# A change to a kernel

A Trainium2 kernel in raw Bass. Each change is traced through the code before it is run; then its result is given, and at the end why.

## The inputs

From the reference program:

~~~python
D_MODEL = 2048
BATCH = 1
SEQ = 1024
DEPTH = 1
CHUNK = 64
Q_BLOCK = 128
N_MIXERS = 4
BRANCH = D_MODEL
EPS = 1e-6
NEG_INF = -1e30
DIFF_V_DIM = 256
DIFF_HEADS = BRANCH // DIFF_V_DIM
DIFF_QK_DIM = DIFF_V_DIM // 2
BAND_HEAD_DIM = 64
BAND_HEADS = BRANCH // BAND_HEAD_DIM
BAND_PAST_CHUNKS = 8
BAND_PAST = BAND_PAST_CHUNKS * CHUNK
BAND_LEN = BAND_PAST + CHUNK
REL_CLIP = 256
FOX_HEAD_DIM = 128
FOX_HEADS = BRANCH // FOX_HEAD_DIM
POOL_WINDOWS = (2, 4, 8, 16)
POOL_GROUP = BRANCH // len(POOL_WINDOWS)
kernel_name = "hybrid_interleaved_streaming_encoder"
_drawn_inputs = setup_inputs
def setup_inputs(seed: int = 0) -> dict:
    key = jax.random.key(seed)
    ks = jax.random.split(key, 24)
    f32 = jnp.float32
    def nrm(k, shape, scale):
        return jax.random.normal(k, shape, f32) * scale
    D, W = D_MODEL, BRANCH
    return {
        "x": nrm(ks[0], (BATCH, SEQ, D), 1.0),
        "c": nrm(ks[1], (BATCH, D), 1.0),
        "ada_w": nrm(ks[2], (DEPTH, D, 3 * D), 0.5 * D ** -0.5),
        "ada_b": nrm(ks[3], (DEPTH, 3 * D), 0.02),
        "norm_pre": 1.0 + nrm(ks[4], (DEPTH, D), 0.05),
        "norm_post": 1.0 + nrm(ks[5], (DEPTH, D), 0.05),
        "diff_w_in": nrm(ks[6], (D, 4 * W), D ** -0.5),
        "diff_w_out": nrm(ks[7], (W, D), W ** -0.5),
        "diff_lambda_q1": nrm(ks[8], (DIFF_QK_DIM,), 0.1),
        "diff_lambda_k1": nrm(ks[9], (DIFF_QK_DIM,), 0.1),
        "diff_lambda_q2": nrm(ks[10], (DIFF_QK_DIM,), 0.1),
        "diff_lambda_k2": nrm(ks[11], (DIFF_QK_DIM,), 0.1),
        "diff_subln": 1.0 + nrm(ks[12], (DIFF_V_DIM,), 0.05),
        "band_w_in": nrm(ks[13], (D, 4 * W), D ** -0.5),
        "band_w_out": nrm(ks[14], (W, D), W ** -0.5),
        "band_rel_bias": nrm(ks[15], (BAND_HEADS, 2 * REL_CLIP + 1), 0.5),
        "fox_w_in": nrm(ks[16], (D, 4 * W + FOX_HEADS), D ** -0.5),
        "fox_w_out": nrm(ks[17], (W, D), W ** -0.5),
        "fox_forget_bias": 2.0 + nrm(ks[18], (FOX_HEADS,), 0.5),
        "pool_w_in": nrm(ks[19], (D, 2 * W), D ** -0.5),
        "pool_w_out": nrm(ks[20], (W, D), W ** -0.5),
        "pool_group_w": nrm(ks[21], (len(POOL_WINDOWS), POOL_GROUP, POOL_GROUP), POOL_GROUP ** -0.5),
        "pool_scale": 1.0 + nrm(ks[22], (W,), 0.1),
    }
def setup_inputs(seed=0):
    import zlib
    import numpy as np
    out = dict(_drawn_inputs(seed))
    spreads = {}
    factors = {'norm_pre': 3.249,
     'norm_post': 3.669,
     'diff_lambda_q1': 6.293,
     'diff_lambda_k1': 8.0,
     'diff_lambda_q2': 6.444,
     'diff_lambda_k2': 5.28,
     'diff_subln': 4.149}
    for name, (base, spread) in spreads.items():
        noise = np.random.default_rng([zlib.crc32(name.encode()), seed]).standard_normal(out[name].shape)
        drawn = base * np.exp(spread * noise) if base else spread * noise
        out[name] = __import__('jax').numpy.asarray(drawn.astype(out[name].dtype))
    for name, factor in factors.items():
        out[name] = (out[name] * factor).astype(out[name].dtype)
    return out
~~~

## The kernel

This version passes the check below. Parts that the changes do not touch are left out, as marked.

~~~python
from contextlib import ExitStack
import concourse.bass as bass
from concourse import mybir
F32 = mybir.dt.float32
F32R = mybir.dt.float32r
ALU = mybir.AluOpType
ACT = mybir.ActivationFunctionType
AX = mybir.AxisListType
P = 128
EPS = 1e-6
LAMBDA_INIT = 0.8 - 0.6
MASKED = -1e30
CHUNK = 64
def build(nc, x, c, ada_w, ada_b, norm_pre, norm_post, w_in, w_out, lq1, lk1, lq2, lk2, subln, out):
    _, SEQ, D = x.shape
    VD = subln.shape[0]
    HEADS = D // VD
    KT = D // P
    TT = SEQ // P
    HALF = SEQ // 2
    HT = HALF // P
    UK = 4
    UNITS = KT // UK
    COLS = 8
    FIRST = 3
    QKSCALE = float(lq1.shape[0]) ** -0.5
    TG = D // P
    AC = 512
    SUBS = 4
    SR = TG // SUBS
    MCH = 2 * D // AC
# ... lines 32 to 46 stand in the diff
            return ctx.enter_context(nc.semaphore(name))
        base = [nc.sbuf_base]
        def at(name, shape, dt, where=None):
            size = 4
            for n in shape[1:]:
                size *= n
            off = base[0] if where is None else where[0]
            off = (off + 31) // 32 * 32
            t = nc.alloc_sbuf_tensor_at(name, shape, dt, offset=off)
            (base if where is None else where)[0] = off + size
            return t
        hT_base = (base[0] + 31) // 32 * 32
        hT_hi_at = [hT_base]
        hT_hi = at("hT_hi", [P, KT, SEQ], F32R)
        hT_lo = at("hT_lo", [P, KT, SEQ], F32R)
        x_tok = at("x_tok", [P, KT, TT, P], F32, hT_hi_at)
        ident = at("ident", [P, P], F32)
        mhalf = at("mhalf", [P, TT], F32)
        w0_raw = at("w0_raw", [P, 2, 2, FIRST * P], F32, [base[0]])
        w_raw = at("w_raw", [P, 4, UK, P], F32)
        w_hi = at("w_hi", [P, 2, UK, P], F32R)
        w_lo = at("w_lo", [P, 2, UK, P], F32R)
        e_at = [base[0]]
# ... lines 70 to 78 stand in the diff
        e_at = [base[0]]
        ones = at("ones", [P, P], F32)
        rows = at("rows", [P, P], F32)
        cols = at("cols", [P, P], F32)
        inv_vd = at("inv_vd", [P, 1], F32)
        eps_c = at("eps_c", [P, 1], F32)
        craw = at("craw", [P, TG], F32)
        cexp = at("cexp", [P, TG], F32)
# ... lines 87 to 103 left out
        h32 = at("h32", [P, 2, SEQ], F32, s_at)
# ... lines 105 to 126 left out
        y_sb = at("y_sb", [P, HT, D], F32, e_at)
        x_sb = at("x_sb", [P, HT, D], F32, e_at)
        hT_lo_at = [hT_hi_at[0]]
        yx = at("yx", [P, KT, SEQ], F32, hT_lo_at)
# ... lines 131 to 133 left out
        ps = ctx.enter_context(nc.psum_tensor("ps", [P, 8, HALF], F32))
        SC, VX, OB = 4, 6, 7
# ... lines 136 to 143 left out
        rows_in, c_in = sem("rows_in"), sem("c_in")
        x_in = [sem(f"x_in{i}") for i in range(TT)]
        ada_in = [sem(f"ada_in{i}") for i in range(4)]
        w0_in = [sem(f"w0_in{i}") for i in range(2)]
        w_in_s = [sem(f"w_in{i}") for i in range(4)]
        consts = sem("consts")
        cols_t, cols_ok = sem("cols_t"), sem("cols_ok")
        lam_p, lam_mm, lam_e, lam_ok = sem("lam_p"), sem("lam_mm"), sem("lam_e"), sem("lam_ok")
        c_e, c_ok = sem("c_e"), sem("c_ok")
        x_sq, x_ms, x_rs, x_sc = sem("x_sq"), sem("x_ms"), sem("x_rs"), sem("x_sc")
        acc_ok, acc_used, mod_mm, mod_ok = sem("acc_ok"), sem("acc_used"), sem("mod_mm"), sem("mod_ok")
        mod_sum_ok = sem("mod_sum_ok")
        xT_mm, h_ok, h_hi, h_lo = sem("xT_mm"), sem("h_ok"), sem("h_hi"), sem("h_lo")
        w0_h, w0_l, w0_used = sem("w0_h"), sem("w0_l"), sem("w0_used")
        gp_ok, gp_mm, gp_cp, gp_st = sem("gp_ok"), sem("gp_mm"), sem("gp_cp"), sem("gp_st")
        w_hi_ok, w_split, w_used = sem("w_hi_ok"), sem("w_split"), sem("w_used")
        proj_done, ev_hi_ok, ev_done = sem("proj_done"), sem("ev_hi_ok"), sem("ev_done")
        oz7_ok, y_moved = sem("oz7_ok"), sem("y_moved")
        vt_mm, vt_hi, vt_done = sem("vt_mm"), sem("vt_hi"), sem("vt_done")
        stored = [sem("stored0"), sem("stored1")]
        q_ld, k_ld, v_ld, z_ld = sem("q_ld"), sem("k_ld"), sem("v_ld"), sem("z_ld")
        s_done, max_done, exp_done = sem("s_done"), sem("max_done"), sem("exp_done")
        rinv_ok, coef_ok, comb_done = sem("rinv_ok"), sem("coef_ok"), sem("comb_done")
        t_done, at_hi_ok, at_done = sem("t_done"), sem("at_hi_ok"), sem("at_done")
        pv_done, sq_done, fac_ok, o_ok = sem("pv_done"), sem("sq_done"), sem("fac_ok"), sem("o_ok")
        pl_mean, pl_ms, pl_rs = sem("pl_mean"), sem("pl_ms"), sem("pl_rs")
        oT_done, ozf_ok, oz_hi_ok, oz_ok, oz_st = (sem("oT_done"), sem("ozf_ok"), sem("oz_hi_ok"),
# ... lines 171 to 182 stand in the diff
            return (G - FIRST) * UNITS + j
        U0 = unit_no(HEADS * COLS, 0)
        USED0 = (HEADS * COLS - FIRST) * (UNITS - 1)
        def bank_of(h, cc, half):
# ... lines 187 to 192 stand in the diff
            def load_ada(s):
                ch, r = s // SUBS, s % SUBS
                if ch:
                    sp.wait_ge(acc_ok, (ch - 1) * TG + (r + 1) * SR)
                src = ada_v[:, r * SR:(r + 1) * SR]
                if ch < MCH:
                    src = src.rearrange("p t (m n) -> p t m n", m=3)[:, :, 0:2, ch * 256:(ch + 1) * 256]
                    dst = ada[:, r].rearrange("p t (m n) -> p t m n", m=2)
                    for m in range(2):
                        sp.dma_start(dst[:, :, m], src[:, :, m]).then_inc(ada_in[r], 16)
                else:
                    g = 2 * D + (ch - MCH) * AC
                    sp.dma_start(ada[:, r], src[:, :, g:g + AC]).then_inc(ada_in[r], 16)
            def load_w0(i):
# ... lines 207 to 209 left out
                sp.dma_start(w0_raw[:, i % 2, :, VD:FIRST * P],
                             w_in_v[:, 2 * i:2 * i + 2, D:D + FIRST * P - VD]).then_inc(w0_in[i % 2], 16)
            def w_cols(h, cc):
                part, m = cc // 2, cc % 2
                return bass.ds(h * VD + (part * D + m * P), P)
            def load_w(h, cc, j):
                n = unit_no(h * COLS + cc, j)
                if not isinstance(n, int) or n >= 4:
                    sp.wait_ge(w_split, n - 3)
                sp.dma_start(w_raw[:, j], w_in_v[:, j * UK:(j + 1) * UK, w_cols(h, cc)]).then_inc(w_in_s[j], 16)
            def store(h, cc, half):
                G, part, m = h * COLS + cc, cc // 2, cc % 2
                tok = slice(half * HALF, (half + 1) * HALF)
                if part == 2:
                    sp.wait_ge(vt_done, h * 4 + (m * 2 + half + 1))
                    dst = v_dr[bass.ds(h * SEQ + half * HALF, HALF)].rearrange("(t p) s d -> p t s d", p=P)
                    src = ev[:, half].rearrange("p s (t d) -> p t s d", t=HT).bitcast(F32)
                    for s in range(2):
                        last = sp.dma_start(dst[:, :, s, m * P:(m + 1) * P], src[:, :, s])
                        last.then_inc(stored[half], 16)
                    return
                sp.wait_ge(ev_done, G * 2 + half + 1)
# ... lines 232 to 239 left out
            def load_qk(h, qb):
# ... lines 241 to 246 left out
                tok = slice(qb * P, (qb + 1) * P)
                hd = bass.ds(h * 4, 4)
                sp.dma_start(q_sb[:, :, :].bitcast(F32), q_dr[hd, :, tok].rearrange("s p n -> p s n")).then_inc(q_ld, 16)
                sp.dma_start(k_sb[:, :, tok].bitcast(F32), k_dr[hd, :, tok].rearrange("s p n -> p s n")).then_inc(k_ld, 16)
            def load_v(h, qb):
# ... lines 252 to 256 left out
                sp.dma_start(v_sb[:, qb].bitcast(F32),
                             v_dr[bass.ds(h * SEQ + qb * P, P)]).then_inc(v_ld, 16)
# ... lines 259 to 298 left out
            for j in range(UNITS):
                load_w(0, FIRST, j)
            g = 0
            for cc in range(FIRST, COLS):
                for j in range(UNITS):
# ... lines 304 to 315 left out
                        for half in range(2):
                            store(0, cc - 1, half)
            load_qk(0, 0)
            sp.wait_ge(gp_cp, 1)
            sp.dma_start(gp_dr[:, :], gpT[0:KT, :]).then_inc(gp_st, 16)
            head_steps(1, True)
            with sp.Fori(2, HEADS - 1) as h:
# ... lines 323 to 334 stand in the diff
                sp.dma_start((hT_hi, hT_lo)[s][:, kts, tok].bitcast(F32),
                             oz_dr[s, kts, :, tok].rearrange("k p n -> p k n")).then_inc(oz_ld[half * UNITS + j], 16)
            def load_oz_first(j):
                if j < UNITS - 1:
                    sp.wait_ge(w_used, USED0 - (UNITS - 2) + j)
                else:
                    sp.wait_ge(proj_done, HEADS * COLS * 2)
                if j == 0:
                    sp.wait_ge(oz_st, ((LH - 1) * NB + HT) * 32)
                load_oz(0, 0, j)
                load_oz(0, 1, j)
            for cc in range(COLS):
                def nxt(j):
                    if cc + 1 < COLS:
                        load_w(LH, cc + 1, j)
# ... lines 350 to 352 left out
                load_v(LH - 1, cc)
# ... lines 354 to 357 left out
                store_oz(*((LH - 1, cc - 1) if cc else (LH - 2, NB - 1)))
                for half in range(2):
                    store(*((LH, cc - 1) if cc else (LH - 1, COLS - 1)), half)
# ... lines 361 to 365 left out
            for qb in range(NB):
                load_v(LH, qb)
                for i in range(3):
# ... lines 369 to 371 left out
                    if i == 0:
# ... lines 373 to 377 left out
                        if qb >= NB - UNITS:
                            sp.wait_ge(oz_st, LH * NB * 32)
                            load_oz(1, 0, qb - NB + UNITS)
                        if qb == 3:
                            for half in range(2):
                                sp.wait_ge(stored[half], HEADS * COLS * 32)
                            sp.wait_ge(gp_st, 16)
                            sp.dma_start(gpb[:, :], gp_dr.rearrange("k p -> (k p)")[None, :].to_broadcast([P, D])).then_inc(gpb_in, 16)
                    if i == 1:
                        if qb == 0:
                            store_oz(LH - 1, NB - 1)
                        load_z(LH, qb)
                        if qb + 1 < NB:
                            load_qk(LH, qb + 1)
            def load_x(half, t):
                r = (half * HT + t) * P
# ... lines 394 to 398 left out
            def store_out(half, t):
                r = (half * HT + t) * P
                if half:
                    for e in range(PARTS):
                        sp.wait_ge(fin, HT + t * PARTS + e + 1)
                        kts = slice(e * KT // PARTS, (e + 1) * KT // PARTS)
                        sp.dma_start(out[0, r:r + P, kts.start * P:kts.stop * P].rearrange("p (k c) -> p k c", c=P),
                                     x_late[:, kts, t * P:(t + 1) * P]).then_inc(out_st, 16)
                else:
# ... lines 408 to 428 stand in the diff
                        store_out(0, e - HT)
            for t in range(HT):
                store_out(1, t)
            sp.wait_ge(out_st, (HT + HT * PARTS) * 16)
        @block.gpsimd
        def _(pool):
            nc.gpsimd.memset(ones[:, :], 1.0).then_inc(consts, 1)
            nc.gpsimd.memset(ident[:, :], 0.0).then_inc(consts, 1)
            pool.wait_ge(consts, 2)
            nc.gpsimd.affine_select(out=ident[:, :], in_=ident[:, :], compare_op=ALU.not_equal, fill=1.0,
# ... lines 439 to 448 left out
            for t in range(TT):
                col = slice(t, t + 1)
                pool.wait_ge(x_sq, t + 1)
                nc.gpsimd.tensor_scalar(rsx[:, col], ssx[:, col], 1.0 / D, EPS, ALU.mult, ALU.add).then_inc(x_ms, 1)
# ... lines 453 to 459 left out
            for k in range(KT):
                for half in range(2):
                    tok = slice(half * HALF, (half + 1) * HALF)
# ... lines 463 to 467 left out
            def out_factor(a):
                pool.wait_ge(sq_done, a + 1)
                nc.gpsimd.tensor_tensor(oms[:, :], oss[:, :], inv_vd[:, :], ALU.mult).then_inc(pl_mean, 1)
# ... lines 471 to 477 left out
                nc.gpsimd.tensor_tensor(ofac[:, :], orr[:, :], rinv[:, 0:1], ALU.mult).then_inc(fac_ok, 1)
# ... lines 479 to 481 left out
            for half in range(2):
                pool.wait_ge(yms_ok, half + 1)
                nc.gpsimd.tensor_scalar(yrs[:, :], yms[:, :], 1.0 / D, EPS, ALU.mult, ALU.add).then_inc(yr1, 1)
                pool.wait_ge(yr1, half + 1)
                nc.gpsimd.tensor_tensor(yrs[:, :], yrs[:, :], mhalf[:, 0:HT], ALU.pow).then_inc(yrs_ok, 1)
        @block.scalar
        def _(act):
            A = nc.scalar.activation
# ... lines 490 to 496 left out
            for t in range(TT):
# ... lines 498 to 503 left out
                A(h32[:, :, :].rearrange("p a (k c) -> p (a k) c", c=P), x_tok[:, :, t, :], ACT.Square,
                  accum_out=ssx[:, t:t + 1]).then_inc(x_sq, 1)
            act.wait_ge(x_sq, TT)
            def h_tile(k):
                act.wait_ge(mod_ok, k // 2 + 1)
                for half in range(2):
                    n = 2 * k + half
                    tok = slice(half * HALF, (half + 1) * HALF)
# ... lines 512 to 537 left out
            def evict(h, cc):
                G, part = h * COLS + cc, cc // 2
                for half in range(2):
                    if part == 2:
                        continue
                    early = isinstance(h, int) and h == 0 and cc < FIRST
                    if early and cc:
                        act.wait_ge(proj_done, FIRST * 2)
                    elif early:
                        act.wait_ge(proj_done, half + 1)
                    else:
                        act.wait_ge(proj_done, G * 2 + half + 1)
                        act.wait_ge(stored[half], G * 32)
                    src = ps[:, bank_of(h, cc, half)]
                    if part == 3:
                        A(evf[:, half], src, ACT.Tanh, scale=0.5).then_inc(ev_hi_ok, 1)
                    else:
                        dst = ev0[:, cc - 1, half, 0] if early and cc else ev[:, half, 0]
                        A(dst, src, ACT.Copy, scale=QKSCALE if part == 0 else 1.0).then_inc(ev_hi_ok, 1)
            def v_high(h, cc, half):
                act.wait_ge(vt_mm, h * 4 + ((cc % 2) * 2 + half + 1))
                A(ev[:, half, 0], ps[:, VX], ACT.Copy).then_inc(vt_hi, 1)
            def exps(h, qb, m):
# ... lines 561 to 563 left out
                A(prob[:, m, 0:n], ps[:, SC:SC + 2].rearrange("p b n -> p (b n)")[:, 0:n], ACT.Exp,
                  bias=nmax[:, m:m + 1], accum_out=lsum[:, m:m + 1]).then_inc(exp_done, 1)
            def oz_high(h, qb):
                a = h * NB + qb
                act.wait_ge(ozf_ok, a + 1)
                if isinstance(h, int) and h == HEADS - 1:
                    dst = hT_hi[:, KT - 2:KT, qb * P:(qb + 1) * P]
                else:
                    dst = oz[:, 0]
                    act.wait_ge(oz_st, a * 32)
                A(dst, ozf[:, :, :], ACT.Copy).then_inc(oz_hi_ok, 1)
            def aT_high(h, qb):
                a = h * NB + qb
                act.wait_ge(t_done, a + 1)
                A(aT_hi[:, 0:qb + 1], ps[:, SC:SC + 2].rearrange("p b (n c) -> p (b n) c", c=P)[:, 0:qb + 1],
                  ACT.Copy).then_inc(at_hi_ok, 1)
            def square(h, qb):
# ... lines 581 to 585 left out
                A(osq[:, :], ps[:, OB, 0:VD], ACT.Square, scale=rinv[:, 0:1], accum_out=oss[:, :]).then_inc(sq_done, 1)
            def step(h, cc, prev_oz):
                G = h * COLS + cc
# ... lines 589 to 601 left out
                split_w(G + 1, 0)
# ... lines 603 to 605 left out
            for cc in range(FIRST, COLS):
                if cc == FIRST:
                    for c0 in range(FIRST):
                        evict(0, c0)
                        if c0 == 0:
                            split_w(cc, 1)
                else:
                    split_w(cc, 1)
                    evict(0, cc - 1)
                split_w(cc, 2)
                if (cc - 1) // 2 == 2:
                    v_high(0, cc - 1, 0)
                split_w(cc, 3)
                if (cc - 1) // 2 == 2:
                    v_high(0, cc - 1, 1)
                split_w(cc + 1, 0)
            for cc in range(COLS):
                step(1, cc, cc > 0)
            with act.Fori(2, HEADS) as h:
# ... lines 625 to 650 stand in the diff
                    else:
# ... lines 652 to 670 stand in the diff
                split_next(u + n0)
                exps(LH, qb, 1)
                oz_high(*((LH, qb - 1) if qb else (LH - 1, NB - 1)))
                tiles_done(u + n0)
                for i in range(1, n1):
                    split_next(u + n0 + i)
                    tiles_done(u + n0 + i)
                if n2:
                    split_next(u + n0 + n1)
                aT_high(LH, qb)
                for i in range(n2):
                    if i:
                        split_next(u + n0 + n1 + i)
                    tiles_done(u + n0 + n1 + i)
# ... lines 685 to 693 stand in the diff
        def _(dve):
            V = nc.vector
            def x_scale(t):
                dve.wait_ge(x_rs, t + 1)
                V.tensor_scalar(x_tok[:, :, t, :], x_tok[:, :, t, :], rsx[:, t:t + 1], None, ALU.mult).then_inc(x_sc, 1)
            dve.wait_ge(c_e, 1)
            V.tensor_scalar(cexp[:, :], cexp[:, :], 1.0, None, ALU.add).then_inc(c_ok, 1)
            dve.wait_ge(c_ok, 1)
            V.reciprocal(cexp[:, :], cexp[:, :]).then_inc(c_ok, 1)
            dve.wait_ge(c_ok, 2)
            V.tensor_tensor(cact[:, :], craw[:, :], cexp[:, :], ALU.mult).then_inc(c_ok, 1)
            dve.wait_ge(c_ok, 3)
            def ada_rows(lo, hi):
                for n in range(lo, hi):
# ... lines 708 to 714 left out
                    dst, w = acc[:, ch % 2, g % 2], ada[:, r, t]
                    if g < 2:
                        i = V.tensor_scalar(dst, w, cact[:, g:g + 1], None, ALU.mult)
# ... lines 718 to 721 left out
            def mod_cols(i):
                dve.wait_ge(mod_mm, i + 1)
                k = 2 * i
                V.tensor_tensor(mod[:, k:k + 2], ps[:, OB, 0:2], cols[:, R_B + k:R_B + k + 2], ALU.add).then_inc(mod_sum_ok, 1)
# ... lines 726 to 728 left out
                V.tensor_tensor(mod[:, KT + k:KT + k + 2], mod[:, KT + k:KT + k + 2],
                                cols[:, R_PRE + k:R_PRE + k + 2], ALU.mult).then_inc(mod_ok, 1)
            ada_rows(0, SR)
            dve.wait_ge(cols_t, 1)
            V.tensor_copy(cols[:, 0:R_LAM + 4], ps[:, OB, 0:R_LAM + 4]).then_inc(cols_ok, 1)
            dve.wait_ge(cols_ok, 1)
            V.tensor_tensor(lamp[:, 0:1], cols[:, R_LAM:R_LAM + 1], cols[:, R_LAM + 1:R_LAM + 2], ALU.mult).then_inc(lam_p, 1)
            V.tensor_tensor(lamp[:, 1:2], cols[:, R_LAM + 2:R_LAM + 3], cols[:, R_LAM + 3:R_LAM + 4], ALU.mult).then_inc(lam_p, 1)
            V.tensor_scalar(sub8[:, :], cols[:, R_SUB:R_SUB + 2], (1.0 - LAMBDA_INIT) / 2, None, ALU.mult).then_inc(cols_ok, 1)
            ada_rows(SR, TG)
            dve.wait_ge(lam_e, 1)
            V.tensor_tensor(lam[:, 2:3], lam[:, 1:2], lam[:, 0:1], ALU.subtract).then_inc(lam_ok, 1)
            dve.wait_ge(lam_ok, 1)
            V.tensor_scalar(lam[:, 3:4], lam[:, 2:3], -LAMBDA_INIT, None, ALU.add).then_inc(lam_ok, 1)
# ... lines 743 to 751 left out
            def split_w(G, j):
                n = unit_no(G, j)
                dve.wait_ge(w_hi_ok, n + 1)
                V.tensor_tensor(w_lo[:, j % 2], w_raw[:, j], w_hi[:, j % 2].bitcast(F32), ALU.subtract).then_inc(w_split, 1)
            def evict(h, cc):
                G, part = h * COLS + cc, cc // 2
                for half in range(2):
                    src = ps[:, bank_of(h, cc, half)]
                    buf = ev0[:, cc - 1, half] if isinstance(h, int) and h == 0 and 0 < cc < FIRST else ev[:, half]
                    if part == 2:
                        dve.wait_ge(proj_done, G * 2 + half + 1)
                        dve.wait_ge(stored[half], G * 32)
                        V.tensor_copy(evf[:, half], src).then_inc(ev_done, 1)
                        continue
                    n = {0: 0, 1: 4, 3: 8}[part] + (cc % 2) * 2 + half + 1
                    dve.wait_ge(ev_hi_ok, h * 12 + n)
                    if part == 3:
                        V.scalar_tensor_tensor(evf[:, half], evf[:, half], 1.0, src, ALU.add, ALU.mult).then_inc(ev_done, 1)
                    elif part == 0:
                        V.scalar_tensor_tensor(buf[:, 1], src, QKSCALE, buf[:, 0].bitcast(F32),
                                               ALU.mult, ALU.subtract).then_inc(ev_done, 1)
                    else:
                        V.tensor_tensor(buf[:, 1], src, buf[:, 0].bitcast(F32), ALU.subtract).then_inc(ev_done, 1)
# ... lines 775 to 798 left out
            def oz_low(h, qb):
                a = h * NB + qb
                dve.wait_ge(oz_hi_ok, a + 1)
                if isinstance(h, int) and h == HEADS - 1:
                    kts, tok = slice(KT - 2, KT), slice(qb * P, (qb + 1) * P)
# ... lines 804 to 807 left out
            def combine(h, qb):
# ... lines 809 to 813 left out
                V.scalar_tensor_tensor(coef[:, :], lsum[:, 0:1], lam[:, 3:4], rinv[:, 1:2], ALU.mult, ALU.mult).then_inc(coef_ok, 1)
                dve.wait_ge(coef_ok, a + 1)
                V.scalar_tensor_tensor(prob[:, 0, 0:n], prob[:, 1, 0:n], coef[:, 0:1], prob[:, 0, 0:n],
                                       ALU.mult, ALU.add).then_inc(comb_done, 1)
# ... lines 818 to 822 left out
            def step(h, cc, prev):
                G = h * COLS + cc
                ph, pc = (h, cc - 1) if cc else (h - 1, COLS - 1)
                last = (h - 1, cc - 1) if cc else (h - 2, NB - 1)
# ... lines 827 to 847 left out
            for cc in range(FIRST, COLS):
                for j in range(1, UNITS + 1):
# ... lines 850 to 852 left out
                    if j == 1:
                        if cc == FIRST:
                            for c0 in range(1, FIRST):
                                evict(0, c0)
                        else:
                            evict(0, cc - 1)
# ... lines 859 to 862 left out
                    if it % SUBS == 0 and it:
# ... lines 864 to 866 left out
                        V.tensor_tensor(mod[:, 2 * KT + k:2 * KT + k + 4], ps[:, OB, 0:4],
                                        cols[:, R_B + 2 * KT + k:R_B + 2 * KT + k + 4], ALU.add).then_inc(mod_ok, 1)
                        if i == GCH - 1:
                            dve.wait_ge(mod_ok, MCH + GCH)
                            V.tensor_tensor(mod[:, 2 * KT:3 * KT], mod[:, 2 * KT:3 * KT], cols[:, R_POST:R_POST + KT],
                                            ALU.mult).then_inc(gp_ok, 1)
                    if it == GCH * SUBS + 2:
                        dve.wait_ge(gp_mm, 1)
                        V.tensor_copy(gpT[0:KT, :], ps[0:KT, OB, 0:P]).then_inc(gp_cp, 1)
                    it += 1
            for cc in range(COLS):
                step(1, cc, cc > 0)
            with dve.Fori(2, HEADS) as h:
# ... lines 880 to 907 stand in the diff
                        kts = slice(e * KT // PARTS, (e + 1) * KT // PARTS)
                        y, r = yx[:, kts, tok], x_late[:, kts, tok]
                        V.scalar_tensor_tensor(r, y, yrs[:, t:t + 1], r, ALU.mult, ALU.add).then_inc(fin, 1)
                else:
                    y, r = y_sb[:, t], x_sb[:, t]
# ... lines 913 to 938 stand in the diff
                    tiles_done(u + i)
                split_next(u + n0)
                maxes(LH, qb, 1)
                gate(*last)
                combine(LH, qb)
                oz_low(*last)
                tiles_done(u + n0)
                for i in range(1, n1):
                    split_next(u + n0 + i)
                    tiles_done(u + n0 + i)
                if n2:
                    split_next(u + n0 + n1)
                aT_low(LH, qb)
                for i in range(n2):
                    if i:
                        split_next(u + n0 + n1 + i)
# ... lines 955 to 969 stand in the diff
                finish(1, t)
        @block.tensor
        def _(pe):
            MM, TR = nc.tensor.matmul, nc.tensor.transpose
            pe.wait_ge(consts, 8)
            pe.wait_ge(rows_in, 8 * 16)
            TR(ps[:, OB, 0:R_LAM + 4], rows[0:R_LAM + 4, :], ident[0:R_LAM + 4, 0:R_LAM + 4]).then_inc(cols_t, 1)
            pe.wait_ge(lam_p, 2)
            MM(ps[:, OB, P:P + 2], ones[:, :], lamp[:, :], start=True, stop=True).then_inc(lam_mm, 1)
            def mod_sum(ch):
# ... lines 980 to 984 left out
                for b in range(4):
                    dst, bc = ps[:, OB, b:b + 1], slice(b * P, (b + 1) * P)
                    for e in range(2):
                        i = MM(dst, acc[:, ch % 2, e, bc], ones[:, 0:1], start=e == 0, stop=e == 1)
                i.then_inc(mod_mm, 1)
            def x_tiles(k, half):
# ... lines 991 to 993 left out
                if k == 0:
                    pe.wait_ge(x_sc, (half + 1) * HT)
# ... lines 996 to 998 left out
            def three(dst, a_hi, a_lo, b_hi, b_lo, start, stop):
                MM(dst, a_hi, b_hi, start=start, stop=False)
                MM(dst, a_hi, b_lo, start=False, stop=False)
                return MM(dst, a_lo, b_hi, start=False, stop=stop)
# ... lines 1003 to 1005 left out
            for k in range(KT):
# ... lines 1007 to 1014 left out
                for n, (half, cc) in enumerate(pairs):
                    tok = slice(half * HALF, (half + 1) * HALF)
                    wc = slice(cc * P, (cc + 1) * P)
                    pe.wait_ge(h_lo, 2 * k + half + 1)
                    last = three(ps[:, bank_of(0, cc, half)], w0_hi[:, i % 2, k % 2, wc], w0_lo[:, i % 2, k % 2, wc],
                                 hT_hi[:, k, tok], hT_lo[:, k, tok], k == 0, k == KT - 1)
                    if k == KT - 1:
                        last.then_inc(proj_done, 1)
                    elif n in (1, 4):
                        x_tiles(k + 1, n // 4)
                if k % 2 and i < MCH - 1:
                    last.then_inc(w0_used, 1)
            def unit(h, cc, j):
                G = h * COLS + cc
                n = unit_no(G, j)
                pe.wait_ge(w_split, n + 1)
                for half in range(2):
                    tok = slice(half * HALF, (half + 1) * HALF)
                    bank = bank_of(h, cc, half)
                    for kk in range(UK):
                        k = j * UK + kk
                        last = three(ps[:, bank], w_hi[:, j % 2, kk], w_lo[:, j % 2, kk], hT_hi[:, k, tok], hT_lo[:, k, tok],
# ... lines 1037 to 1041 left out
            def v_turn(h, cc, half):
                G = h * COLS + cc
# ... lines 1044 to 1050 left out
            def scores(h, qb, m):
# ... lines 1052 to 1060 left out
                for b in range(0, n, HALF):
                    e = min(b + HALF, n)
                    dst = ps[:, SC + b // HALF, 0:e - b]
                    own = e == n
                    last = three(dst, q_sb[:, 2 * m], q_sb[:, 2 * m + 1], k_sb[:, 2 * m, b:e], k_sb[:, 2 * m + 1, b:e], True, not own)
                    if own:
                        last = MM(ps[:, SC + b // HALF, e - b - P:e - b], mcol[0:1, :], mrow[0:1, :], start=False, stop=True)
                last.then_inc(s_done, 1)
            def turn(h, qb):
                a = h * NB + qb
                pe.wait_ge(comb_done, a + 1)
                for b in range(qb + 1):
                    last = TR(ps[:, SC + b // HT, (b % HT) * P:(b % HT + 1) * P], prob[:, 0, b * P:(b + 1) * P], ident[:, :])
                last.then_inc(t_done, 1)
            def weighted(h, qb):
# ... lines 1076 to 1079 left out
                for b in range(qb + 1):
                    last = three(ps[:, OB, 0:VD], aT_hi[:, b], aT_lo[:, b], v_sb[:, b, 0], v_sb[:, b, 1], b == 0, b == qb)
                last.then_inc(pv_done, 1)
            def o_turn(h, qb):
                a = h * NB + qb
                pe.wait_ge(o_ok, a + 1)
                for m in range(2):
                    last = TR(ps[:, OB, VD + m * P:VD + (m + 1) * P], o_sb[:, m * P:(m + 1) * P], ident[:, :])
                last.then_inc(oT_done, 1)
            def step(h, cc, prev):
                ph, pc = (h, cc - 1) if cc else (h - 1, COLS - 1)
                G = h * COLS + cc
                scores(h - 1, cc, 0)
                pe.wait_ge(ev_done, (G - 1) * 2)
# ... lines 1094 to 1107 left out
            for cc in range(FIRST, COLS):
                pe.wait_ge(ev_done, 2 if cc == FIRST else 2 * (cc - 1))
                for j in range(UNITS):
# ... lines 1111 to 1115 left out
                        mod_sum(MCH + g // SUBS - 1)
                    if g == GCH * SUBS + 2:
                        pe.wait_ge(gp_ok, 1)
                        TR(ps[0:KT, OB, 0:P], mod[:, 2 * KT:3 * KT], ident[:, :]).then_inc(gp_mm, 1)
            pe.wait_ge(gp_cp, 1)
            for cc in range(COLS):
                step(1, cc, cc > 0)
            with pe.Fori(2, HEADS) as h:
# ... lines 1124 to 1161 stand in the diff
                scores(LH, qb, 0)
                for i in range(n0):
                    tick(u + i)
                scores(LH, qb, 1)
                o_turn(*((LH, qb - 1) if qb else (LH - 1, NB - 1)))
                for i in range(n1):
                    tick(u + n0 + i)
                turn(LH, qb)
                for i in range(n2):
                    tick(u + n0 + n1 + i)
# ... lines 1172 to 1179 stand in the diff
def kernel(**inputs):
    import numpy as _np
    import concourse.bacc as _bacc
    from concourse import mybir as _mybir
    from concourse.bass_utils import run_bass_kernel_spmd as _run
    nc = _bacc.Bacc("TRN2", target_bir_lowering=False, num_devices=1, dynamic_dma_scratch_size=1024)
    arrays, args = {}, []
    for name in _INS:
# ... lines 1188 to 1194 left out
~~~

## The check

Each version is built for the chip and then run in the instruction-level simulator with its race detector on. The run must end, and the outputs must be finite and agree with the reference within bounds. A version can fail by a data race, a semaphore race, a deadlock, NaN or inf, wrong values, a read of memory that it has not written, or a refusal by the build. The simulator fills memory that was never written with NaN and refuses most reads of bytes that still belong to an earlier tile.

## Change 1, to the kernel above

~~~diff
--- before.py
+++ after.py
@@ -32,15 +32,15 @@
     GCH = D // AC
     NB = SEQ // P
     AHEAD = 4
-    OT = 2 * KT
-    OUT = [(o, j) for j in range(UNITS - 1) for o in range(4)] + [(o, UNITS - 1) for o in range(4)]
-    OUT += [(o, j) for o in range(4, OT) for j in range(UNITS)]
-    END = {o: u for u, (o, j) in enumerate(OUT) if j == UNITS - 1}
-    SLOTS = [(1, 1, 1), (1, 1, 1), (1, 1, 1), (1, 1, 0), (1, 2, 2), (2, 2, 2), (2, 2, 2), (2, 2, 2)]
-    assert sum(SLOTS[qb][i] for qb in range(4) for i in range(3)) < 12
+    GC = HALF
+    GROUPS = D // GC
+    OUTS = 2 * GROUPS * KT
+    END = [(G + 1) * KT - 1 for G in range(2 * GROUPS)]
+    SLOTS = [(1, 1, 1), (1, 1, 1), (1, 1, 1), (1, 1, 1), (1, 1, 2), (2, 2, 2), (2, 2, 2), (2, 2, 2)]
+    assert sum(map(sum, SLOTS[:HT])) + SLOTS[HT][0] < KT - 2
     PARTS = 2
-    EARLY = 8
-    assert END[EARLY] + 3 > sum(map(sum, SLOTS)) > END[EARLY - 1]
+    EARLY = 2
+    assert END[EARLY] >= sum(map(sum, SLOTS)) > END[EARLY - 1]
     ctx = ExitStack()
     with ctx:
         def sem(name):
@@ -70,9 +70,8 @@
         ev = at("ev", [P, 2, 2, HALF], F32R)
         evf = at("evf", [P, 2, HALF], F32)
         gpb = at("gpb", [P, D], F32, e_at)
-        yT = at("yT", [P, 2, HALF], F32, e_at)
-        ysq = at("ysq", [P, P], F32)
-        yss = at("yss", [P, HT, KT], F32)
+        ysq = at("ysq", [P, GC], F32, e_at)
+        yss = at("yss", [P, HT, GROUPS], F32)
         yms = at("yms", [P, HT], F32)
         yrs = at("yrs", [P, HT], F32)
         assert e_at[0] <= base[0]
@@ -171,12 +170,10 @@
                                                    sem("oz_ok"), sem("oz_st"))
         oz_ld = [sem(f"oz_ld{i}") for i in range(2 * UNITS)]
         gpb_in, xh_in = sem("gpb_in"), sem("xh_in")
-        out_done, yT_ok, yx_done, y_ok, yss_ok = (sem("out_done"), sem("yT_ok"), sem("yx_done"),
-                                                  sem("y_ok"), sem("yss_ok"))
+        out_done, y_ok, yss_ok = sem("out_done"), sem("y_ok"), sem("yss_ok")
         yms_ok, yr1, yrs_ok, fin, out_st = sem("yms_ok"), sem("yr1"), sem("yrs_ok"), sem("fin"), sem("out_st")
         ada_v = ada_w[0].rearrange("(p t) n -> p t n", t=TG)
         w_in_v = w_in.rearrange("(k p) n -> p k n", p=P)
-        w_out_v = w_out.rearrange("(k p) n -> p k n", p=P)
         x_v = x[0].rearrange("(t p) (k c) -> p t k c", p=P, c=P)
         R_B, R_PRE, R_POST, R_SUB, R_LAM = 0, 3 * KT, 4 * KT, 5 * KT, 5 * KT + 2
         def unit_no(G, j):
@@ -187,6 +184,8 @@
             if isinstance(h, int) and h == 0 and cc < FIRST:
                 return (2, 0, 4)[cc] + half
             return cc % 2 * 2 + half
+        def bank_done(G, t):
+            return (out_done, G * (HT - 1) + t + 1) if t < HT - 1 else (w_used, USED0 + END[G] + 1)
         block = ctx.enter_context(nc.Block())
         @block.sync
         def _(sp):
@@ -323,12 +322,12 @@
                 head_steps(h, False)
             LH = HEADS - 1
             def load_wo(u):
-                if u < len(OUT):
-                    o, j = OUT[u]
-                    ct = o % KT
+                if u < OUTS:
+                    g, k = u // KT % GROUPS, u % KT
                     sp.wait_ge(w_split, U0 + u - 3)
                     sp.dma_start(w_raw[:, u % 4],
-                                 w_out_v[:, j * UK:(j + 1) * UK, ct * P:(ct + 1) * P]).then_inc(w_in_s[u % 4], 16)
+                                 w_out[k * P:(k + 1) * P, g * GC:(g + 1) * GC].rearrange("p (a c) -> p a c", c=P),
+                                 ).then_inc(w_in_s[u % 4], 16)
             def load_oz(half, s, j):
                 tok = slice(half * HALF, (half + 1) * HALF)
                 kts = slice(j * UK, min((j + 1) * UK, KT - 2))
@@ -408,21 +407,22 @@
                     sp.wait_ge(fin, t + 1)
                     sp.dma_start(out[0, r:r + P, :], x_sb[:, t]).then_inc(out_st, 16)
             moved = u - 4
-            for u in range(moved, len(OUT) + 3):
+            last0 = END[GROUPS - 1]
+            for u in range(moved, OUTS):
                 load_wo(u + 4)
                 e = (u - moved - 3) // 2
                 if (u - moved - 3) % 2 == 0 and 0 <= e < UNITS + HT:
                     if e == 0:
-                        sp.wait_ge(y_moved, 1)
+                        sp.wait_ge(y_moved, HT)
                         sp.wait_ge(oz7_ok, NB)
                     if e < UNITS:
                         load_oz(1, 1, e)
                     else:
                         load_x(0, e - UNITS)
-                e = (u - END[KT - 1] - 3) // 2
-                if (u - END[KT - 1] - 3) % 2 == 0 and 0 <= e < 2 * HT:
+                e = (u - last0 - 3) // 2
+                if (u - last0 - 3) % 2 == 0 and 0 <= e < 2 * HT:
                     if e == 0:
-                        sp.wait_ge(w_used, USED0 + END[KT - 1] + 1)
+                        sp.wait_ge(w_used, USED0 + last0 + 1)
                     if e < HT:
                         load_x(1, e)
                     else:
@@ -625,26 +625,19 @@
                 for cc in range(COLS):
                     step(h, cc, True)
             LH = HEADS - 1
-            def y_square(o):
-                act.wait_ge(y_ok, o + 1)
-                if o == KT:
-                    act.wait_ge(yms_ok, 1)
-                for t in range(HT):
-                    if o + t:
-                        act.wait_ge(yss_ok, o * HT + t)
-                    A(ysq[:, :], ps[:, VX, t * P:(t + 1) * P], ACT.Square,
-                      accum_out=yss[:, t, o % KT:o % KT + 1]).then_inc(yss_ok, 1)
-            def y_evict(o):
-                act.wait_ge(w_used, USED0 + END[o] + 1)
-                if o == 0:
+            def y_square(G, t):
+                act.wait_ge(*bank_done(G, t))
+                if G == 0 and t == 0:
                     for half in range(2):
                         act.wait_ge(stored[half], HEADS * COLS * 32)
-                if o >= 2:
-                    act.wait_ge(yx_done, o - 1)
-                A(yT[:, o % 2], ps[:, o % 4], ACT.Copy).then_inc(yT_ok, 1)
+                if G == GROUPS and t == 0:
+                    act.wait_ge(yms_ok, 1)
+                if G + t:
+                    act.wait_ge(yss_ok, G * HT + t)
+                A(ysq[:, :], ps[:, t], ACT.Square, accum_out=yss[:, t, G % GROUPS:G % GROUPS + 1]).then_inc(yss_ok, 1)
             def split_next(u):
                 n = u + 1
-                if n < len(OUT):
+                if n < OUTS:
                     act.wait_ge(w_in_s[n % 4], (HEADS * COLS - FIRST + n // 4 + 1) * 16)
                     if n == 1:
                         act.wait_ge(proj_done, HEADS * COLS * 2)
@@ -652,19 +645,17 @@
                         act.wait_ge(w_used, USED0 + n - 1)
                     A(w_hi[:, n % 2], w_raw[:, n % 4], ACT.Copy).then_inc(w_hi_ok, 1)
             def tiles_done(u):
-                for o in range(OT):
-                    if END[o] == u - 1:
-                        y_evict(o)
-                    if END[o] == u - 3:
-                        y_square(o)
+                if u in END:
+                    for t in range(HT):
+                        y_square(u // KT, t)
             u = 0
             for qb in range(NB):
                 n0, n1, n2 = SLOTS[qb]
                 split_next(u)
+                if qb == 0:
+                    evict(LH, COLS - 1)
                 exps(LH, qb, 0)
                 tiles_done(u)
-                if qb == 0:
-                    evict(LH, COLS - 1)
                 for i in range(1, n0):
                     split_next(u + i)
                     tiles_done(u + i)
@@ -685,9 +676,9 @@
                 square(LH, qb)
                 u += n0 + n1 + n2
             split_next(u)
-            tiles_done(u)
+            split_next(u + 1)
             oz_high(LH, NB - 1)
-            for v in range(u + 1, len(OUT) + 3):
+            for v in range(u + 2, OUTS):
                 split_next(v)
                 tiles_done(v)
         @block.vector
@@ -880,28 +871,28 @@
                 for cc in range(COLS):
                     step(h, cc, True)
             LH = HEADS - 1
-            def y_scale(o):
-                if o == 0:
+            def y_scale(G, t):
+                half, g = G // GROUPS, G % GROUPS
+                if G == 0 and t == 0:
                     dve.wait_ge(gpb_in, 16)
-                ct = o % KT
-                dve.wait_ge(yx_done, o + 1)
-                if o < EARLY:
-                    dst = yx[:, ct, HALF:SEQ].rearrange("p (t c) -> p t c", c=P)
-                elif o < KT:
-                    dst = y_sb[:, :, ct * P:(ct + 1) * P]
+                dve.wait_ge(yss_ok, G * HT + t + 1)
+                kts, tok = slice(g * GC // P, (g + 1) * GC // P), slice(t * P, (t + 1) * P)
+                if G < EARLY:
+                    dst = yx[:, kts, HALF + t * P:HALF + (t + 1) * P]
+                elif half == 0:
+                    dst = y_sb[:, t, g * GC:(g + 1) * GC].rearrange("p (k c) -> p k c", c=P)
                 else:
-                    dst = yx[:, ct, 0:HALF].rearrange("p (t c) -> p t c", c=P)
-                V.tensor_tensor(dst, ps[:, VX].rearrange("p (t c) -> p t c", c=P),
-                                gpb[:, ct * P:(ct + 1) * P].rearrange("p (o c) -> p o c", o=1).to_broadcast([P, HT, P]),
-                                ALU.mult).then_inc(y_ok, 1)
+                    dst = yx[:, kts, tok]
+                V.tensor_tensor(dst, ps[:, t].rearrange("p (k c) -> p k c", c=P),
+                                gpb[:, g * GC:(g + 1) * GC].rearrange("p (k c) -> p k c", c=P), ALU.mult).then_inc(y_ok, 1)
             def y_rms(half):
-                dve.wait_ge(yss_ok, (half + 1) * KT * HT)
+                dve.wait_ge(yss_ok, (half + 1) * GROUPS * HT)
                 V.tensor_reduce(out=yms[:, :], in_=yss[:, :, :], axis=AX.X, op=ALU.add).then_inc(yms_ok, 1)
             def finish(half, t):
                 if t == 0:
                     dve.wait_ge(yrs_ok, half + 1)
                     dve.wait_ge(xh_in, (half + 1) * HT * 16)
-                    dve.wait_ge(y_ok, (half + 1) * KT)
+                    dve.wait_ge(y_ok, (half + 1) * GROUPS * HT)
                 if half:
                     tok = slice(t * P, (t + 1) * P)
                     for e in range(PARTS):
@@ -913,26 +904,26 @@
                     V.scalar_tensor_tensor(r, y, yrs[:, t:t + 1], r, ALU.mult, ALU.add).then_inc(fin, 1)
             def split_next(u):
                 n = u + 1
-                if n < len(OUT):
+                if n < OUTS:
                     dve.wait_ge(w_hi_ok, U0 + n + 1)
                     V.tensor_tensor(w_lo[:, n % 2], w_raw[:, n % 4], w_hi[:, n % 2].bitcast(F32), ALU.subtract).then_inc(w_split, 1)
             def tiles_done(u):
-                for o in range(OT):
-                    if END[o] == u - 3:
-                        y_scale(o)
-                if u == END[KT - 1] + 4:
+                if u in END:
+                    for t in range(HT):
+                        y_scale(u // KT, t)
+                if u == END[GROUPS - 1] + 1:
                     y_rms(0)
-                if 0 <= u - END[KT - 1] - 5 < HT:
-                    finish(0, u - END[KT - 1] - 5)
+                if 0 <= u - END[GROUPS - 1] - 3 < HT:
+                    finish(0, u - END[GROUPS - 1] - 3)
             u = 0
             for qb in range(NB):
                 n0, n1, n2 = SLOTS[qb]
                 last = (LH, qb - 1) if qb else (LH - 1, NB - 1)
                 split_next(u)
+                if qb == 0:
+                    evict(LH, COLS - 1)
                 maxes(LH, qb, 0)
                 out_scale(*last)
-                if qb == 0:
-                    evict(LH, COLS - 1)
                 tiles_done(u)
                 for i in range(1, n0):
                     split_next(u + i)
@@ -955,15 +946,17 @@
                     tiles_done(u + n0 + n1 + i)
                 u += n0 + n1 + n2
             split_next(u)
-            tiles_done(u)
+            split_next(u + 1)
             out_scale(LH, NB - 1)
             gate(LH, NB - 1)
             oz_low(LH, NB - 1)
-            dve.wait_ge(y_ok, EARLY)
-            V.tensor_copy(y_sb[:, :, 0:EARLY * P].rearrange("p t (k c) -> p k t c", c=P),
-                          yx[:, 0:EARLY, HALF:SEQ].rearrange("p k (t c) -> p k t c", c=P)).then_inc(y_moved, 1)
-            for v in range(u + 1, len(OUT) + 3):
+            for v in range(u + 2, OUTS):
                 split_next(v)
+                if v < u + 2 + HT:
+                    t, n = v - u - 2, EARLY * GC // P
+                    dve.wait_ge(y_ok, EARLY * HT)
+                    V.tensor_copy(y_sb[:, t, 0:n * P].rearrange("p (k c) -> p k c", c=P),
+                                  yx[:, 0:n, HALF + t * P:HALF + (t + 1) * P]).then_inc(y_moved, 1)
                 tiles_done(v)
             y_rms(1)
             for t in range(HT):
@@ -1124,38 +1117,28 @@
                 for cc in range(COLS):
                     step(h, cc, True)
             LH = HEADS - 1
-            def y_turn(o):
-                pe.wait_ge(yT_ok, o + 1)
-                if o:
-                    pe.wait_ge(yss_ok, o * HT)
-                else:
-                    pe.wait_ge(vt_done, HEADS * 4)
+            def tick(u):
+                if u >= OUTS:
+                    return
+                G, k = divmod(u, KT)
+                half = G // GROUPS
+                if G % GROUPS == 0 and k % UK == 0:
+                    pe.wait_ge(oz_ld[half * UNITS + k // UK], 2 * 16)
+                if G % GROUPS == 0 and k == KT - 2:
+                    pe.wait_ge(oz7_ok, (half + 1) * HT)
+                if u == 0:
+                    pe.wait_ge(ev_done, HEADS * COLS * 2)
+                pe.wait_ge(w_split, U0 + u + 1)
+                b_hi = w_hi[:, u % 2].rearrange("p a c -> p (a c)")
+                b_lo = w_lo[:, u % 2].rearrange("p a c -> p (a c)")
                 for t in range(HT):
-                    i = TR(ps[:, VX, t * P:(t + 1) * P], yT[:, o % 2, t * P:(t + 1) * P], ident[:, :])
-                i.then_inc(yx_done, 1)
-            def tick(u):
-                if u < len(OUT):
-                    o, j = OUT[u]
-                    half = o // KT
-                    tok = slice(half * HALF, (half + 1) * HALF)
-                    if j == 0:
-                        if o < 4:
-                            pe.wait_ge(ev_done, HEADS * COLS * 2 - (2 if o < 2 else 3 - o))
-                        else:
-                            pe.wait_ge(yT_ok, o - 3)
-                    if o == half * KT:
-                        pe.wait_ge(oz_ld[half * UNITS + j], 2 * 16)
-                        if j == UNITS - 1:
-                            pe.wait_ge(oz7_ok, (half + 1) * HT)
-                    pe.wait_ge(w_split, U0 + u + 1)
-                    for kk in range(UK):
-                        k = j * UK + kk
-                        last = three(ps[:, o % 4], w_hi[:, u % 2, kk], w_lo[:, u % 2, kk], hT_hi[:, k, tok], hT_lo[:, k, tok],
-                                     k == 0, k == KT - 1)
-                    last.then_inc(w_used, 1)
-                for o in range(OT):
-                    if END[o] == u - 2:
-                        y_turn(o)
+                    if k == 0 and G:
+                        pe.wait_ge(y_ok, (G - 1) * HT + t + 1)
+                    tok = slice((half * HT + t) * P, (half * HT + t + 1) * P)
+                    last = three(ps[:, t], hT_hi[:, k, tok], hT_lo[:, k, tok], b_hi, b_lo, k == 0, k == KT - 1)
+                    if k == KT - 1 and t < HT - 1:
+                        last.then_inc(out_done, 1)
+                last.then_inc(w_used, 1)
             u = 0
             for qb in range(NB):
                 n0, n1, n2 = SLOTS[qb]
@@ -1172,8 +1155,9 @@
                 weighted(LH, qb)
                 u += n0 + n1 + n2
             tick(u)
+            tick(u + 1)
             o_turn(LH, NB - 1)
-            for v in range(u + 1, len(OUT) + 3):
+            for v in range(u + 2, OUTS):
                 tick(v)
 _INS = ["x", "c", "ada_w", "ada_b", "norm_pre", "norm_post", "diff_w_in", "diff_w_out", "diff_lambda_q1",
         "diff_lambda_k1", "diff_lambda_q2", "diff_lambda_k2", "diff_subln"]
~~~

### Trace

1. Diff, hunk by hunk.
- Constants: OUT becomes OUTS, GC, GROUPS; END is per group; SLOTS and EARLY change.
- SBUF: `yT` is gone, `ysq` is [P,512] in `e_at`, `yss` is [P,HT,GROUPS].
- Semaphores `yT_ok` and `yx_done` are gone; `out_done` stays.
- `bank_done` is new.
- SP: `load_wo` takes 128×512 blocks of `w_out`; the tail waits `y_moved` HT and counts from `last0`.
- ACT: `y_square(G,t)` reads `ps[:, t]`; `evict` moves before `exps`.
- DVE: `y_scale(G,t)`, four-part move, `evict` before `maxes`.
- PE: `tick` makes token-major tiles in banks 0–3; `y_turn` is gone.

2. Constants. KT=16, HT=4, GROUPS=4, OUTS=128, END=15,31,…,127. SLOTS sums to 3·4+4+18=34. First assert: 12+1=13<14. Second: END[2]=47 ≥ 34 > END[1]=31. Both hold.

3. Shapes. `w_raw[:, u % 4]` is [P,4,128]; the source block rearranged with c=128 matches. `b_hi` merges to [128,512]; the stationary `hT_hi[:, k, tok]` is [128,128]; `ps[:, t]` is 512 fp32. The Trainium skill's PSUM page limits one matmul output to a 2 KiB bank, which this fills exactly. `y_scale` has three [P,4,128] views with one PSUM input. Each is legal.

4. Meaning. Row block k of `w_out` meets feature tile k of hT, as `(k p)` did. `three(..., hT_hi, hT_lo, b_hi, b_lo, ...)` sums hi·hi, hi·lo and lo·hi. The result is token by output column; the square takes raw y and the scale multiplies by gpb per column. The arithmetic agrees with the transposed form it replaces.

5. Does the overlay of `ysq` trample live data? From `e_at` at ev's base: gpb 8 KiB covers ev's 8 KiB; ysq 2 KiB covers `evf[:, 0]`. The sum 10 KiB is under 12 KiB, so the assert holds. The first write waits `stored[half]` at HEADS*COLS*32 for both halves in `y_square(0,0)`, so the last evf store has finished. gpb's load has the same wait.

6. Bank reuse. PE at u=15 increments `out_done` 1,2,3 for t=0..2, and `w_used` to USED0+16 for t=3. `bank_done(0,t)` asks exactly these. ACT squares bank t, `yss_ok`=t+1; DVE waits `G * HT + t + 1`, scales, `y_ok`=t+1; PE at u=16 waits `(G - 1) * HT + t + 1` = 1..4 before restarting each bank. At G=7: `out_done` 22..24, and USED0+128 for t=3. PE, ACT and DVE never meet in a bank.

7. First trip. Tick 0 writes banks 0–3, all of which the last columns used. It waits `ev_done` 128, which covers both halves of column 63. Could that wait deadlock, as PE has o_turn of the prior head behind it? DVE now runs `evict(LH, COLS - 1)` before `out_scale`, and ACT runs it before `exps`; ACT's needs `proj_done` and `stored` 63·32. The store of column 62 is in SP's cc=7 trip, before anything of the last head's qb loop. The removed `vt_done` wait guarded VX, which the new output does not touch. The cycle does not form on the printed lines.

8. hT readiness. At u=0,4,8,12 PE waits `oz_ld[0..3]` at 32; at u=14 `oz7_ok` 4. Slots place u=12 in n0, 13 in n1, 14 and 15 in n2 of qb=4. `o_turn(LH,3)` precedes tick 13, and DVE's `oz_low(3)` precedes `tiles_done(13)`. So the wait at 14 is satisfiable. At u=64..76 the `oz_ld[4..7]` waits apply, and at 78 `oz7_ok` 8.

9. The middle trip with END=15: ACT and DVE call `tiles_done(15)` after aT_high/aT_low(4); PE's tick 15 follows `turn(4)` and precedes `weighted`. Unit 15 is split by `split_next(14)` before aT_low. For END=31 (n1 of qb=7), combine(7) is already done, ticks 30 and 31 run before `turn(7)`, and tick 32 waits `y_ok` 5..8. Does anything ahead of DVE's `y_scale(1)` need tick 32? `split_next(31)` makes n=32, needing `w_used` USED0+31, tick 30. No.

10. Split slots. n=2 waits `w_used` USED0+1, so slot 0 is free; n=1 waits `proj_done`. After the loop u=34: `split_next(34)` and `(35)` make 35 and 36; n=36 needs tick 34, and PE runs ticks 34 and 35 before `o_turn`. The loop from 36 makes 37 on; END has no 34 or 35, so no group is skipped. Loads run four units ahead after `w_split` of the old slot. The exact slot loop on SP is left out.

11. Early y. G=0,1 write `yx[:, 0:8, HALF...]`, that is hT_lo's second token half, after the projection is over. `oz_low` writes tiles 14–15 there, disjoint. The four copies at v=36..39 wait `y_ok` 8 and raise `y_moved` to 4; SP waits 4 before `load_oz(1, 1, 0)`. A possible hang: SP stops at u=37 with unit 41 loaded, while DVE needs only unit 40 to reach v=39. This clears.

12. y_sb overlays attention storage whose exact placement is left out. The copies come after `oz_low(LH, NB - 1)`, which follows gate, o_turn, weighted and oz_high; G=2 is written at u=47, later still. `finish(0,t)` reads the copied part: `xh_in` comes from loads issued after SP's `y_moved` wait, so that read is ordered, as the y_scale part is through `y_ok` 16.

13. Half 1. `yx[:, kts, tok]` lies over hT_lo's first token half, read last at u=63; G=4 scales after u=79. `yss` column reuse waits `yms_ok` 1. `load_x(1, e)` waits `w_used` USED0+64. SP is then at u=66 with unit 70 loaded. store_out(0) comes at u=74..80, while `finish(0,t)` runs at u=66..69, needing at most unit 70. The lines of load_x itself are left out. Last trip: `range(u + 2, OUTS)` reaches 127, then `y_rms(1)` waits `yss_ok` 32, which ACT reaches in the same trip.

14. Weighing. No fault is met. The riskiest new access is PE restarting bank t for the next group while ACT or DVE may read it; `pe.wait_ge(y_ok, (G - 1) * HT + t + 1)` closes it, with `yss_ok` ordering ACT before DVE. Remaining doubt is in unseen SP waits. The forecast is a pass.

Verdict before the run: it passes the check (chance of passing: 84 in 100).

### Result

The version passed the check.

## Why change 1 passed

A near version failed with a data race:

~~~text
PsumBankConflict: PSUM bank conflict (core 0): DVE READ(ps) and the earlier Activation READ(ps) both use PSUM bank 0, partitions 0-31, and nothing orders them: the earlier instruction is Activation instruction #784 and engine DVE is only synchronized with Activation instructions through #783.
Prior Instruction I-3155 : ACT Activation wait:S[stored1]>=2048 out=[dt.float32@ysq_61_set:[[512, 128], [1, 512]], dt.float32@yss_62_set:[[16, 128], [1, 1]]] in=[dt.float32@ps_set:[[4096, 128], [1, 512]], 0, 1, 0] func=ActivationFunctionType.Square  update:S[yss_ok]++1
[cut]
~~~

From that version to this one:

~~~diff
--- before.py
+++ after.py
@@ -876,5 +876,5 @@
                 if G == 0 and t == 0:
                     dve.wait_ge(gpb_in, 16)
-                dve.wait_ge(*bank_done(G, t))
+                dve.wait_ge(yss_ok, G * HT + t + 1)
                 kts, tok = slice(g * GC // P, (g + 1) * GC // P), slice(t * P, (t + 1) * P)
                 if G < EARLY:
@@ -1135,5 +1135,4 @@
                     if k == 0 and G:
                         pe.wait_ge(y_ok, (G - 1) * HT + t + 1)
-                        pe.wait_ge(yss_ok, (G - 1) * HT + t + 1)
                     tok = slice((half * HT + t) * P, (half * HT + t + 1) * P)
                     last = three(ps[:, t], hT_hi[:, k, tok], hT_lo[:, k, tok], b_hi, b_lo, k == 0, k == KT - 1)
~~~

The near version broke at one matmul bank with two readers. In `y_square`, ACT squares `ps[:, t]`, and in `y_scale`, DVE multiplies the same bank by `gpb`. Both become ready when PE finishes the tile.

In the near version DVE waited `bank_done(G, t)`, the same event ACT waits for, so nothing ordered the two reads. The message names an ACT Square of bank 0 that waits `S[stored1]>=2048`. That matches `y_square(0, 0)`, whose `stored` wait is HEADS*COLS*32 = 2048. The DVE side is cut off in the message and is likely `y_scale(0, 0)`. DVE was synchronized only through Activation #783, one short of #784.

Here `dve.wait_ge(yss_ok, G * HT + t + 1)` makes DVE wait for that very Square, giving the chain PE, ACT, DVE. PE's `y_ok` wait before restarting bank t then covers ACT's read as well, so dropping its own `yss_ok` wait loses no order.

The rule is in the message and agrees with the Trainium skill's PSUM page: two engines may not be in one bank and quadrant unordered, and two reads count. That page reports ScalarE-read with VectorE-read raising `PSUM_COLLISION` on trn2, mostly with wrong data. This kernel on a chip: not run.

The trace in hindsight. Step 6 decided it: it follows PE to ACT through `bank_done`, ACT to DVE through `yss_ok`, and DVE to PE through `y_ok`, with the right counts for the first and last groups. Step 14 ranks PE's restart of a bank as the riskiest access. The near run failed instead on the two readers, which step 14 names only as support.



Step 11's trip u=37 and unit 41 rest on the unprinted start of SP's `u`. Step 12 rests on unprinted placement and, like step 13, on the unprinted body of `load_x`; step 7 speaks only for printed lines. The pass settles these doubts for the simulator's checks, not for a chip.

To carry over. When a change lets two engines read one PSUM bank directly after the matmul, check that the second reader waits for the first reader's own increment or for one that covers it, since waiting for the same matmul leaves the two reads unordered.
